# A change to a kernel

A Trainium2 kernel in Tile. Each change is traced through the code before it is run; then its result is given, and at the end why.

## The inputs

From the reference program:

~~~python
D_MODEL = 1024
BATCH = 1
SEQ = 256
DEPTH = 1
DEC_BATCH = 1
DEC_SEQ = 1024
PAST_LEN = 128
N_GROUPS = 4
D_POOL = D_MODEL
D_CONV = D_MODEL
D_FNET = D_MODEL
G_POOL = D_POOL // N_GROUPS
G_FNET = D_FNET // N_GROUPS
POOL_WINDOWS = (2, 4, 8, 16)
CONV_WIDTH = 31
CONV_PAD = CONV_WIDTH // 2
D_FF = 4 * D_MODEL
D_PLE = 256
N_BRANCH = 3
D_IN = D_POOL + 2 * D_CONV + D_FNET + N_BRANCH * D_MODEL
SPLITS = (D_POOL, D_POOL + 2 * D_CONV, D_POOL + 2 * D_CONV + D_FNET)
EPS = 1e-6
kernel_name = "hybrid_pool_conv_fourier_encoder"
_first_inputs = setup_inputs
_narrow_inputs = setup_inputs
~~~

The reference program's inputs, by name, type and shape:

~~~text
x_prompt: float32 [1, 256, 1024]
x_sample: float32 [1, 1024, 1024]
p_prompt: float32 [1, 1, 256, 256]
p_sample: float32 [1, 1, 1024, 256]
norm_mix_g: float32 [1, 1024]
w_in: float32 [1, 1024, 7168]
b_gate: float32 [1, 3072]
pool_w: float32 [1, 4, 256, 256]
pool_scale: float32 [1, 1024]
conv_w: float32 [1, 31, 1024]
conv_b: float32 [1, 1024]
conv_ln_g: float32 [1, 1024]
conv_ln_b: float32 [1, 1024]
conv_out_w: float32 [1, 1024, 1024]
fnet_w: float32 [1, 4, 256, 256]
w_o: float32 [1, 1024, 1024]
norm_ff_g: float32 [1, 1024]
w_ff1: float32 [1, 1024, 4096]
w_ff2: float32 [1, 4096, 1024]
norm_ple_g: float32 [1, 1024]
w_ple_gate: float32 [1, 1024, 1024]
w_ple_proj: float32 [1, 256, 1024]
final_norm_g: float32 [1024]
~~~

## The kernel

This version passes the check below. Parts that the changes do not touch are left out, as marked.

~~~python
from collections import deque
import numpy as np
import concourse.bass as bass
import concourse.tile as tile
from concourse import mybir
F32 = mybir.dt.float32
F32R = mybir.dt.float32r
AF = mybir.ActivationFunctionType
ALU = mybir.AluOpType
P = 128
KT = 8
S = 1024
R = 256
T = S + R
SLOT = 1288
WIDE = 1328
GAP = 15
TAPS = 31
# ... lines 19 to 24 stand in the diff
V_GMIX, V_GFF, V_GPLE, V_GFIN, V_BG, V_PS, V_CB, V_LG, V_LB, V_CWT = 0, 8, 16, 24, 32, 56, 64, 72, 80, 88
NV = V_CWT + KT * TAPS
NEDGE = 4 * 40
NCONST = NV + P + 10 + 1 + 4 + NEDGE
class Weights:
    def __init__(self, nc, pool, units):
        self.nc, self.pool, self.units = nc, pool, units
        self.raw, self.split = {}, {}
        self.loaded = self.prepared = self.at = 0
    def load(self, upto, parts=1):
        todo = []
        while self.loaded < min(upto, len(self.units)):
            i = self.loaded
            if self.units[i][1] is not None:
                self.raw[i] = self.pool.tile([P, 1024], F32, tag="wr", bufs=2, name=f"wr{i}")
                for c in range(0, 1024, 1024 // parts):
                    cols = slice(c, c + 1024 // parts)
                    todo.append(lambda t=self.raw[i][:, cols], src=self.units[i][1][:, cols]:
                                self.nc.sync.dma_start(out=t, in_=src))
# ... lines 44 to 53 left out
    def prepare_parts(self, parts):
        raw = self.raw.pop(self.prepared)
        hi, lo = self.operands()
        for c in range(0, 1024, 1024 // parts):
            cols = slice(c, c + 1024 // parts)
# ... lines 59 to 62 left out
    def operands(self):
        i = self.prepared
        self.prepared += 1
        self.split[i] = tuple(self.pool.tile([P, 1024], F32R, tag=t, bufs=3, name=f"{t}{i}") for t in ("wh", "wl"))
        return self.split[i]
    def prepare(self, upto):
        nc = self.nc
        while self.prepared < min(upto, len(self.units)):
            i = self.prepared
            self.load(i + 1)
            raw = self.raw.pop(i)
            eng = self.units[i][0]
            hi, lo = self.operands()
            if eng in "dq":
                nc.vector.tensor_copy(out=hi, in_=raw)
            else:
                nc.scalar.activation(out=hi, in_=raw, func=AF.Copy)
            (nc.gpsimd if eng in "pq" else nc.vector).tensor_tensor(
                out=lo, in0=raw, in1=hi[:, :].bitcast(F32), op=ALU.subtract)
    def next(self, ahead=2, loads=3):
        i = self.at
        self.at += 1
        self.prepare(i + 1 + ahead)
        self.load(i + loads + ahead)
        return self.split.pop(i)
def trunk_tile(tc, nc, a):
    from contextlib import ExitStack
# ... lines 90 to 101 stand in the diff
    count = [0]
    def slot(tag, dt=F32, name="x"):
        count[0] += 1
        cols = WIDE if tag in "vc" else SLOT
        return bp.tile([P, cols], dt, tag=tag, bufs=BUFS[tag], name=f"{name}{count[0]}")
# ... lines 107 to 118 stand in the diff
    o = NV
    ident = cst[:, o:o + P]
    o += P
    mhalf = cst[:, o:o + 10]
    o += 10
    ones_col = cst[:, o:o + 1]
    o += 1
# ... lines 126 to 130 left out
    def vec(base, i):
        return cst[:, base + i:base + i + 1]
    bg = deque()
    def pump(budget):
        while bg and budget > 0:
            try:
                budget -= next(bg[0])
            except StopIteration:
# ... lines 139 to 150 stand in the diff
    TB = tuple((b, b, n) for b, n in NB)
    def mtile(ps, w, xs, wcs, blocks=TB, xo=0, first=True, last=True):
        for j, (x, wc) in enumerate(zip(xs, wcs)):
            passes(ps, w, x, wc, xo, blocks, first and j == 0, last and j == len(xs) - 1)
    def split(src, tag, name, cols=T, lo_tag=None, eng=dve):
        hi = slot(tag, dt=F32R, name=name + "h")
        lo = slot(lo_tag or tag, dt=F32R, name=name + "l")
# ... lines 158 to 163 stand in the diff
        for _ in token_sums(pc, ss, lo, hi):
            pass
        return rsqrt_of(pc, n)
    def token_sums(pc, ss, lo=0, hi=T):
        for j in range((hi - lo) // P):
            pe.matmul(pc[:, j:j + 1], ss[:, lo + j * P:lo + (j + 1) * P], ones_col, start=True, stop=True)
            yield
    def rsqrt_of(pc, n):
        count[0] += 1
        c = cp.tile([P, 10], F32, tag="cmp", bufs=2, name=f"cmp{count[0]}")
        r = cp.tile([P, 10], F32, tag="cmr", bufs=2, name=f"cmr{count[0]}")
        dve.tensor_scalar(out=c[:, :n], in0=pc[:, :n], scalar1=1.0 / 1024.0, scalar2=EPS,
                          op0=ALU.mult, op1=ALU.add)
        pool.tensor_tensor(out=r[:, :n], in0=c[:, :n], in1=mhalf[:, :n], op=ALU.pow)
        return r
    def token_rows(r, dst, lo=0, hi=T, by_dma=True):
        n = (hi - lo) // P
        if by_dma:
            ps = sm_psum()
            pe.matmul(ps[:n, :P], r[:, :n], ident, start=True, stop=True)
            count[0] += 1
            rt = cp.tile([10, P], F32, tag="cmt", bufs=1, name=f"cmt{count[0]}")
            act.activation(out=rt[:n, :], in_=ps[:n, :P], func=AF.Copy)
            d = dp.tile([1, T], F32, tag=f"rt{count[0]}", name=f"d_rt{count[0]}")
            sp.dma_start(out=d[:, lo:hi].rearrange("o (j p) -> (o j) p", p=P), in_=rt[:n, :])
            sp.dma_start(out=dst[:, lo:hi], in_=d[:, lo:hi].to_broadcast([P, hi - lo]))
            return
        for j0 in range(0, n, 4):
            ps = sm_psum()
            m = min(4, n - j0)
            for j in range(m):
                pe.matmul(ps[:, j * P:(j + 1) * P], r[:, j0 + j:j0 + j + 1].to_broadcast([P, P]), ident,
                          start=True, stop=True)
            act.activation(out=dst[:, lo + j0 * P:lo + (j0 + m) * P], in_=ps[:, :m * P], func=AF.Copy)
    def token_stat(ss, dst, by_dma=True):
        token_rows(token_rsqrt(ss), dst, by_dma=by_dma)
    def stat_steps(ss, dst, k0, k1):
        r = []
        return {k0: lambda: r.append(token_rsqrt(ss)), k1: lambda: token_rows(r[0], dst)}
    w_in = a["w_in"]
    folded = [spill(1024, "wf") for _ in range(8)]
    pool_in = [spill(2048, "wp") for _ in range(3)]
    w_fold = a["w_fold"]
    units = [("d", a["w_proj"][0]), ("d", a["w_proj"][1]), ("d", a["w_fnet"][0]), ("d", w_fold[0]), ("d", w_fold[1])]
    units += [("d", a["w_fnet"][1])] + [("p", w_fold[i]) for i in range(2, 6)] + [("q", w_fold[6]), ("q", w_fold[7])] + [(None, None)] * 2
    units += [("p", pool_in[g][:, n * 1024:(n + 1) * 1024]) for g in (2, 1, 0) for n in (1, 0)]
    units += [("a", w_in[24]), ("a", w_in[25])]
    units += [("a", folded[g]) for g in range(4)]
    units += [("a", a["w_sp"])]
    units += [("a", folded[4 + g]) for g in range(4)]
    for i in range(8):
        units += [("a", w_in[8 + i]), ("a", w_in[i])]
        if i < 7:
# ... lines 217 to 231 stand in the diff
        sp.dma_start(out=t[:, :1024], in_=a["w_pool"][b])
        return t
    PARTS = (slice(0, 512), slice(512, T)), (slice(0, T),)
    pt = []
    halves = W.load(1, 2)
    halves[0]()
    for k in range(2):
        t = slot("q", name="pT")
        for cols in PARTS[k]:
            sp.dma_start(out=t[:, cols], in_=a["pT"][k][:, cols])
        pt.append(t)
        if k == 0:
            halves[1]()
    W.load(2)
    F = []
    for k in range(KT):
        t = slot("F", name="xT")
        sp.dma_start(out=t[:, :T], in_=a["xT"][k])
        F.append(t)
    sp.dma_start(out=cst, in_=a["cst"])
    wpr = pool_raw(0, "s")
    W.load(4)
    rb = row_tile("rb")
    proj_d = spill(8 * T, "proj")
    ph, mw_t, mw_d, X = [], [], [], []
    ss = slot("c", name="ss")
    def square(k):
        if k == 0:
            act.activation(out=ss[:, :T], in_=F[k][:, :T], func=AF.Square)
        else:
            sq = slot("v", name="sq")
# ... lines 263 to 267 left out
    def proj(ps, w, i, k, between=None):
# ... lines 269 to 275 left out
        sp.dma_start(out=proj_d[:, i * T:(i + 1) * T], in_=prj.pop(i)[:, :T])
# ... lines 277 to 291 left out
        for src, h, l, n in ((pm_[:, :512], t[:, :512], t[:, 512:1024], 512),
                             (ps_[:4], mid[0][:4, g * 256:(g + 1) * 256], mid[1][:4, g * 256:(g + 1) * 256], 256)):
# ... lines 294 to 305 left out
    def fold_step(g, h, eng=act):
        w, m = W.next(0, 1), wp[g // 2]
        ps = mm_psum()
# ... lines 309 to 314 left out
        src = ps[:, :1024].rearrange("p (k n j) -> p n k j", n=2, k=4)
        cols = slice(h * 512, (h + 1) * 512)
# ... lines 317 to 332 left out
        sp.dma_start(out=pool_in[g].rearrange("p (n x) -> p n x", n=2)[:, :, cols],
                     in_=st[:, :1024].rearrange("p (n x) -> p n x", n=2))
# ... lines 335 to 338 left out
        hi = slot("R", dt=F32R, name="xnh")
        xnh.append(hi)
        return act.activation(out=hi[:, :T], in_=F[k][:, :T], func=AF.Copy)
    def xn_lo(k, eng=dve):
        lo = slot("R", dt=F32R, name="xnl")
# ... lines 344 to 346 left out
    E = mybir.EngineType
    with tc.manual_schedule(engines={E.PE, E.DVE, E.Activation, E.Pool}):
        steps = W.prepare_parts(2)
# ... lines 350 to 356 left out
        for _ in steps:
# ... lines 358 to 360 left out
        wp = [pool_slots(), None]
        W.prepare(2)
        w = W.next(0, 1)
        pss = [mm_psum(), mm_psum()]
        for k, blocks, inner in ((0, TB[:1], 1), (0, TB[1:], 1), (1, TB, 0)):
            (wh, wl), (xh, xl) = w, ph[k]
            order = [(j, n) for j in range(3) for n in range(2)]
            if not inner:
                order.sort(key=lambda jn: jn[1])
            for j, n in order:
                ww, xx = ((wh, xh), (wl, xh), (wh, xl))[j]
                wc = k * 512 + n * P
# ... lines 373 to 393 left out
        ps = proj_tile(4)
# ... lines 395 to 401 left out
        wp[1] = pool_slots()
# ... lines 403 to 406 left out
        ps = mm_psum()
# ... lines 408 to 410 left out
        ps = mm_psum()
# ... lines 412 to 472 left out
        last = xn_hi(7), xn_lo(7)
# ... lines 474 to 507 left out
    def pooled(i, u):
        win = 1 + i // 2
        e = edge[:, (win - 1) * 40:win * 40]
        s, lo, hi = u, 0, 1304
        bufs = [slot("c", name="w1"), slot("c", name="w2")]
# ... lines 513 to 523 left out
        for c0, c1, e0 in ((8, 16, 0), (1024, 1048, 8), (1288, 1296, 32)):
            dve.tensor_tensor(out=s[:, c0:c1], in0=s[:, c0:c1], in1=e[:, e0:e0 + c1 - c0], op=ALU.mult)
        r = bufs[win % 2]
        for c0, n, o0 in ((8, S, 0), (1040, R, S)):
# ... lines 528 to 532 left out
    def pair(xs, blocks=TB, between=()):
        between = dict(between)
        ws = [W.next(), W.next(1)]
        pss = [mm_psum(), mm_psum()]
        for k in range(len(xs) + 2):
            for n in range(2):
                j = k - 2 * n
                if 0 <= j < len(xs):
                    ins = passes(pss[n], ws[n], xs[j], K8[j], 0, blocks, j == 0, j == len(xs) - 1)
            if k in between:
                with tc.issue_after(ins.ins):
                    between[k]()
        return pss
    inside = {}
    def single():
        w = W.next()
        ps = mm_psum()
        for j in range(KT):
            ins = passes(ps, w, X[j], K8[j], 0, TB, j == 0, j == KT - 1)
            if j in inside:
                with tc.issue_after(ins.ins):
                    inside.pop(j)()
        return ps
    def up_evac(i, ps):
        u = slot("v", name="up")
        for c0, c1 in ((0, 8), (1032, 1040), (1296, 1304)):
# ... lines 559 to 564 left out
        ps = single()
# ... lines 566 to 570 left out
    Z = []
# ... lines 572 to 586 left out
    for i, ps in enumerate(pss_u):
# ... lines 588 to 592 left out
        ps = single()
# ... lines 594 to 611 left out
        for po, xo, n in blocks:
# ... lines 613 to 625 left out
        ps = mm_psum()
        mtile(ps, w, Z, K8, EB)
        u_evac(("e", g), ps, EB, EW)
    wh, wl = W.next()
    dve.tensor_copy(out=wh.rearrange("p (k j) -> p k j", k=KT)[:, :, 4:8],
                    in_=f32(wl.rearrange("p (k j) -> p k j", k=KT)[:, :, 0:4]))
    ps = mm_psum()
# ... lines 633 to 640 left out
        ps = mm_psum()
        mtile(ps, w, Z, K8, OB, xo=EW)
# ... lines 643 to 688 left out
    SW, waiting, free = [], deque(), []
    def swish_splits():
        while free and waiting:
            SW.append(split(C[waiting.popleft()], "R", "sw"))
            yield 1.4
    def layernorm():
# ... lines 695 to 703 left out
        ss = slot("v", name="lss")
        for i in range(8):
# ... lines 706 to 710 left out
            else:
                sq = slot("c", name="lsq")
# ... lines 713 to 715 left out
        rb = row_tile("rb")
# ... lines 717 to 719 left out
        for i in range(8):
# ... lines 721 to 728 left out
            waiting.append(i)
            yield from swish_splits()
    for i in range(8):
        pg = single()
# ... lines 733 to 737 left out
        for c0, c1 in ((0, 8), (520, 527), (655, HV), (HV, HV + 7), (HV + 519, HV + 527), (HV + 655, 2 * HV)):
# ... lines 739 to 755 left out
    def reload(d, tag="s", name="rl", cols=T, dt=F32):
        t = slot(tag, dt=dt, name=name)
        (pool if dt == F32R else sp).dma_start(out=t[:, :cols], in_=d)
        return t
    X = SW
    M = [None] * 8
# ... lines 762 to 795 left out
        for j, pair in enumerate(PAIRS):
# ... lines 797 to 814 left out
    def last_tokens(g, loc, ps):
# ... lines 816 to 826 left out
        last = loc["last"] = cp.tile([P, 8], F32, tag="last", bufs=2, name=f"last{count[0]}")
# ... lines 828 to 837 left out
        eng.tensor_tensor(out=y[:, :T], in0=y[:, :T], in1=gt[:, :T], op=ALU.mult)
# ... lines 839 to 842 left out
    def position_dft(m, loc):
        g, ct = divmod(m, 2)
        gt = reload(gate_d[16 + m])
        ps = mm_psum()
# ... lines 847 to 872 left out
        add = [loc[g]["last"][:, 4 * ct + n:4 * ct + n + 1] for n in range(4)]
# ... lines 874 to 886 left out
    steps = [("conv", 0), ("conv", 1)] + [("pool", 0), ("pool", 1)]
# ... lines 888 to 893 left out
    loc = [{} for _ in range(4)]
    ahead = deque(step_load(*s) for s in steps[:2])
    for n, (kind, m) in enumerate(steps):
        if n + 2 < len(steps):
            ahead.append(step_load(*steps[n + 2]))
        now = ahead.popleft()
        if kind == "pool":
            pool_out(m, *now)
            continue
# ... lines 903 to 907 left out
        if m == 7:
            first = channel_dft(0, loc[0])
            inside.update({0: lambda: (usp_load(), dft_load(0, "R")),
                           1: lambda: dft_load(1, "R"),
                           2: lambda: (dft_load(2, "R"), dft_load(3, "R"))})
            inside.update({k: lambda: next(first) for k in range(4, KT)})
        if m == 0:
            pss = pair(X)
# ... lines 916 to 922 stand in the diff
            pass
        dve.tensor_tensor(out=now[:, :T], in0=ps[:, :T], in1=now[:, :T], op=ALU.mult)
        gated.append((7, now))
        for g in range(3):
            if g < 2:
                m_load(g + 2)
            pos = [position_dft(2 * g + ct, loc) for ct in range(2)]
            chan = channel_dft(g + 1, loc[g + 1])
            for c in "0000C00C1C011C+1C111":
                if c == "+":
                    gate_mult(pool)
                    gate_add()
                else:
                    next(chan if c == "C" else pos[int(c)])
# ... lines 937 to 943 stand in the diff
                gate_add()
# ... lines 945 to 1064 stand in the diff
                             in_=proj_d.rearrange("p (k t) -> p k t", t=T)[:, 4 * h:4 * h + 4, S:T])
    with tc.manual_schedule(engines={E.PE, E.DVE, E.Activation, E.Pool}):
# ... lines 1067 to 1073 stand in the diff
            return t[:, (n % 4) * R:(n % 4 + 1) * R]
        def gate_a(n):
            t = quarter(tk, n)
            dve.tensor_tensor(out=t, in0=pss[n][:, :R], in1=rb2[:, S:T], op=ALU.mult)
            act.activation(out=t, in_=t, func=AF.Sigmoid)
        def gate_b(n):
            i = order[n]
            t = quarter(tk, n)
            h = H[i][:, S:T]
            dve.tensor_tensor(out=t, in0=t, in1=quarter(pj2[i // 4], i), op=ALU.mult)
            dve.tensor_tensor(out=h, in0=h, in1=t, op=ALU.add)
        def gate_c(n, eng, between=lambda: None):
            i = order[n]
            h = H[i][:, S:T]
            sq = wk[:, (1 + n % 4) * R:(2 + n % 4) * R] if n else fs2
            act.activation(out=sq, in_=h, func=AF.Square)
            between()
            if n:
                eng.tensor_tensor(out=fs2, in0=fs2, in1=sq, op=ALU.add)
            act.activation(out=quarter(hy[i // 4], i), in_=h, func=AF.Copy, scale=vec(V_GFIN, i))
        def out_first(i, eng):
            y = H[i][:, :S]
            if eng is dve:
                dve.scalar_tensor_tensor(out=y, in0=y, scalar=vec(V_GFIN, i), in1=rb[:, :S],
                                         op0=ALU.mult, op1=ALU.mult)
            else:
                eng.tensor_tensor(out=y, in0=y, in1=rb[:, :S], op=ALU.mult)
            sp.dma_start(out=a["yT"][i][:, :S], in_=y)
        by_dve = {4: (0, 1), 5: (2,), 6: (3,)}
        by_pool = {4: (4,), 7: (5,)}
        base = W.at
        for n, i in enumerate(order):
            w = kept[i] if i in kept else W.next(0, 1)
            if n == 3:
                r = token_rsqrt(fs, 0, S)
                W.prepare(base + 3)
            if n == 4:
# ... lines 1111 to 1117 stand in the diff
                gate_c(m, pool)
            for k in by_dve.get(n, ()):
                out_first(k, dve)
            if n < 2:
                next(steps)
            if n == 7:
                gate_b(6)
# ... lines 1125 to 1128 left out
            if n == 1:
                next(steps, None)
            if n == 0:
                W.load_into([slot("s", name="wr") for _ in range(2)])
            for k in by_pool.get(n, ()):
                out_first(k, pool)
            if n != 2:
                W.prepare(base + n + 1)
            if 0 < n < 3:
                k = 3 + n
                act.activation(out=H[k][:, :S], in_=H[k][:, :S], func=AF.Copy, scale=vec(V_GFIN, k))
# ... lines 1140 to 1144 left out
        token_rows(r, rb, S, T, by_dma=False)
# ... lines 1146 to 1182 left out
    hi = _round12(t)
# ... lines 1184 to 1189 left out
def _edge_table():
# ... lines 1191 to 1202 left out
    return out.reshape(1, 160)
def _layout(i):
    f = np.float32
    def unit(w, m):
        return w.reshape(KT, P, m, P).transpose(2, 1, 0, 3).reshape(m, P, KT * P)
    out = {}
    out["xT"] = np.ascontiguousarray(np.concatenate([i["x_sample"][0], i["x_prompt"][0]], 0).T).reshape(KT, P, T)
    out["pT"] = np.ascontiguousarray(np.concatenate([i["p_sample"][0, 0], i["p_prompt"][0, 0]], 0).T).reshape(2, P, T)
    w = i["w_in"][0]
    wf = w[:, 3 * 1024:4 * 1024]
    cols = []
    mid = np.zeros((1024, P), f)
    for g in range(4):
        b = wf[:, g * 256:(g + 1) * 256]
        fold = np.zeros((1024, P), f)
        fold[:, 1:] = b[:, :128:-1]
        mid[:, g] = b[:, 128]
        cols += [b[:, :128], fold]
    out["w_in"] = unit(np.concatenate([w[:, 1024:3 * 1024]] + cols + [w[:, 4 * 1024:]], 1), 48)
    out["w_fold"] = w[:, :1024].reshape(2, 512, 4, 2, P).transpose(2, 0, 4, 3, 1).reshape(8, P, 1024)
    out["w_sp"] = unit(mid, 1)[0]
    out["w_conv"] = unit(i["conv_out_w"][0], 8)
# ... lines 1225 to 1231 stand in the diff
    def cols_of(v, n):
        return v.reshape(n, P).T
    cst = [cols_of(i[n], m) for n, m in (
        ("norm_mix_g", 8), ("norm_ff_g", 8), ("norm_ple_g", 8), ("final_norm_g", 8), ("b_gate", 24),
        ("pool_scale", 8), ("conv_b", 8), ("conv_ln_g", 8), ("conv_ln_b", 8))]
    cst.append(i["conv_w"][0].reshape(TAPS, KT, P).transpose(2, 1, 0).reshape(P, KT * TAPS))
    cst += [np.eye(P, dtype=f), np.full((P, 10), -0.5, f), np.ones((P, 1), f),
# ... lines 1239 to 1242 left out
    return {k: np.ascontiguousarray(v, dtype=f) for k, v in out.items()}
def kernel(**inputs):
    import concourse.bacc as bacc
    from concourse.bass_utils import run_bass_kernel_spmd
    arrays = _layout({k: np.asarray(v) for k, v in inputs.items()})
    nc = bacc.Bacc("TRN2", target_bir_lowering=False, num_devices=1)
    aps = {k: nc.dram_tensor(f"in_{k}", v.shape, F32, kind="ExternalInput").ap() for k, v in arrays.items()}
    aps["yT"] = nc.dram_tensor("out_yT", (KT, P, T), F32, kind="ExternalOutput").ap()
    with tile.TileContext(nc) as tc:
        trunk_tile(tc, nc, aps)
    res = run_bass_kernel_spmd(nc, [{f"in_{k}": v for k, v in arrays.items()}], core_ids=[0])
    y = res.results[0]["out_yT"].reshape(1024, T)
    return (np.ascontiguousarray(y[:, S:].T).reshape(1, R, 1024), np.ascontiguousarray(y[:, :S].T).reshape(1, S, 1024))
~~~

## The check

Each version is built for the chip and then run in the instruction-level simulator with its race detector on. The run must end, and the outputs must be finite and agree with the reference within bounds. A version can fail by a data race, a semaphore race, a deadlock, NaN or inf, wrong values, a read of memory that it has not written, or a refusal by the build. The simulator fills memory that was never written with NaN and refuses most reads of bytes that still belong to an earlier tile. Tile gives a tile its slot at its first write; tiles of one tag take their slots in the order in which the code first writes them, while other ready work may be reordered; a deadlock over slots is found when the kernel is built.

## Change 1, to the kernel above

~~~diff
--- before.py
+++ after.py
@@ -19,6 +19,8 @@
 HT = (TAPS + 1) // 2
 HV = 664
 HC = 648
+NH = T // 2
+HB = ((0, 0, 320), (512, 320, 320))
 NB = ((0, 512), (512, 512), (1024, 256))
 EW, OW = 642, 638
 EPS = 1e-6
@@ -90,12 +92,20 @@
     with ExitStack() as ctx:
         _trunk(ctx, tc, nc, a)
 def _trunk(ctx, tc, nc, a):
+    from contextlib import ExitStack
     cp = ctx.enter_context(tc.tile_pool(name="const", bufs=1))
     wp = ctx.enter_context(tc.tile_pool(name="wts", bufs=2))
     bp = ctx.enter_context(tc.tile_pool(name="big", bufs=1))
     dp = ctx.enter_context(tc.tile_pool(name="spill", bufs=1, space=bass.MemoryType.DRAM))
-    pm = ctx.enter_context(tc.tile_pool(name="pm", bufs=2, space=bass.MemoryType.PSUM))
-    pq = ctx.enter_context(tc.tile_pool(name="pq", bufs=2, space=bass.MemoryType.PSUM))
+    psum = {}
+    def psum_pools(stack, n, **pools):
+        psum.clear()
+        for name, (banks, bufs) in pools.items():
+            pool_ = stack.enter_context(tc.tile_pool(name=f"{name}{n}", bufs=bufs, space=bass.MemoryType.PSUM,
+                                                     reuse_waits="tile"))
+            psum[name] = pool_, banks
+    stage_psum = ExitStack()
+    psum_pools(stage_psum, 0, mm=(3, 2), sm=(1, 2))
     ctx.enter_context(tc.manual_schedule(engines={mybir.EngineType.SP}))
     dve, act, pe, pool, sp = nc.vector, nc.scalar, nc.tensor, nc.gpsimd, nc.sync
     BUFS = dict(R=16, F=8, v=2, c=2, q=2, s=3)
@@ -107,12 +117,14 @@
     def spill(cols, name):
         count[0] += 1
         return dp.tile([P, cols], F32, tag=f"{name}{count[0]}", name=f"d_{name}{count[0]}")
+    def psum_tile(tag):
+        count[0] += 1
+        pool_, banks = psum[tag]
+        return pool_.tile([P, 512 * banks], F32, tag=tag, name=f"{tag}{count[0]}")
     def mm_psum():
-        count[0] += 1
-        return pm.tile([P, 1536], F32, tag="mm", name=f"mm{count[0]}")
+        return psum_tile("mm")
     def sm_psum():
-        count[0] += 1
-        return pq.tile([P, 512], F32, tag="sm", name=f"sm{count[0]}")
+        return psum_tile("sm")
     def f32(ap):
         return ap.bitcast(F32)
     cst = cp.tile([P, NCONST], F32, name="cst")
@@ -139,12 +151,12 @@
                 bg.popleft()
     def drain():
         pump(1e9)
-    def passes(ps, w, x, wc, xo, blocks, first, last, between=None):
+    def passes(ps, w, x, wc, xo, blocks, first, last, between=None, resumed=False):
         (wh, wl), (xh, xl) = w, x
         for n, (ww, xx) in enumerate(((wh, xh), (wh, xl), (wl, xh))):
             for po, xb, size in blocks:
                 ins = pe.matmul(ps[:, po:po + size], ww[:, wc:wc + P], xx[:, xo + xb:xo + xb + size],
-                                start=first and n == 0, stop=last and n == 2)
+                                start=first and n == 0, stop=last and n == 2, skip_group_check=resumed)
                 if between:
                     next(between, None)
         return ins
@@ -158,6 +170,16 @@
         act.activation(out=hi[:, :cols], in_=src[:, :cols], func=AF.Copy)
         eng.tensor_tensor(out=lo[:, :cols], in0=src[:, :cols], in1=f32(hi[:, :cols]), op=ALU.subtract)
         return hi, lo
+    def half_operand(src, tag, name, eng=dve):
+        t = slot(tag, dt=F32R, name=name)
+        hi, lo = t[:, :NH], t[:, NH:2 * NH]
+        act.activation(out=hi, in_=src, func=AF.Copy)
+        eng.tensor_tensor(out=lo, in0=src, in1=f32(hi), op=ALU.subtract)
+        return hi, lo
+    def by_blocks(x):
+        return x.rearrange("p (b c) -> p b c", c=NH // 2)
+    def half_of(ps):
+        return ps[:, :1024].rearrange("p (b c) -> p b c", c=512)[:, :, :NH // 2]
     def token_rsqrt(ss, lo=0, hi=T):
         n = (hi - lo) // P
         pc = sm_psum()
@@ -217,15 +239,12 @@
             units += [("a", w_in[26 + 2 * i]), ("a", w_in[27 + 2 * i])]
     units += [("a", w_in[40 + i]) for i in range(8)]
     units += [("d", a["w_conv"][i]) for i in range(8)]
-    units += [("d", a["w_o"][i]) for i in range(8)]
-    for j in range(8):
-        units += [("d", a["w_ff1"][4 * j + i]) for i in range(4)]
-        units += [("d", a["w_ff2"][4 * j + i]) for i in range(4)]
-    units += [("q", a["w_gate"][i]) for i in range(8)] + [("p", a["w_gate"][i]) for i in range(5)]
+    units += [("a", a["w_o"][i]) for _ in range(2) for i in range(8)]
     def row_tile(name):
         count[0] += 1
         return cp.tile([P, T], F32, tag="rb", bufs=1, name=f"{name}_{count[0]}")
-    W = Weights(nc, wp, units)
+    wpool = wp
+    W = Weights(nc, wpool, units)
     K8 = [k * P for k in range(KT)]
     def pool_raw(b, tag):
         t = slot(tag, name="wpr")
@@ -916,7 +935,9 @@
         ps = pss[m] if m < 2 else single()
         if m < 7:
             conv_out(m, ps, now)
-    X = []
+    MG = [[None] * KT, [None] * KT]
+    def merged_split(k, half, eng=dve):
+        MG[half][k] = half_operand(M[k][:, half * NH:half * NH + NH], "R", "mg", eng)
     bs = row_tile("bs")
     with tc.manual_schedule(engines={E.PE, E.DVE, E.Activation, E.Pool}):
         for _ in first:
@@ -937,7 +958,9 @@
             for _ in chan:
                 pass
             if g == 2:
-                X += [split(M[k], "R", "mg", eng=(dve, pool)[k]) for k in range(2)]
+                for k in range(2):
+                    for half in range(2):
+                        merged_split(k, half, (dve, pool)[k])
             next(pos[1])
             gate_mult(pool)
             if g < 2:
@@ -945,120 +968,389 @@
         pos = [position_dft(6 + ct, loc) for ct in range(2)]
         for _ in range(6):
             next(pos[0])
-        X += [split(M[2], "R", "mg")]
+        merged_split(2, 0)
+        merged_split(2, 1)
         gate_add()
         next(pos[0])
         gate_mult(pool)
         for _ in range(6):
             next(pos[1])
-        X += [split(M[3], "R", "mg")]
+        merged_split(3, 0)
+        merged_split(3, 1)
         gate_add()
         next(pos[1])
         gate_mult(pool)
         for k in range(4, KT):
             if k > 5:
                 gate_add()
-            X.append(split(M[k], "R", "mg"))
+            merged_split(k, 0)
+        for k in range(4, KT):
+            merged_split(k, 1)
     H = [None] * 8
-    ss = None
-    def square_sum(i, ss, h, lo=0, hi=T, tag="v", sq_tag="q"):
-        if ss is None:
-            ss = slot(tag, name="hss")
-            act.activation(out=ss[:, lo:hi], in_=h[:, lo:hi], func=AF.Square)
-        else:
-            sq = slot(sq_tag, name="hsq")
-            act.activation(out=sq[:, lo:hi], in_=h[:, lo:hi], func=AF.Square)
-            dve.tensor_tensor(out=ss[:, lo:hi], in0=ss[:, lo:hi], in1=sq[:, lo:hi], op=ALU.add)
-        return ss
-    def scaled_split(h, g, name):
-        hi = slot("R", dt=F32R, name=name + "h")
-        lo = slot("R", dt=F32R, name=name + "l")
-        act.activation(out=hi[:, :T], in_=h[:, :T], func=AF.Copy, scale=g)
-        dve.scalar_tensor_tensor(out=lo[:, :T], in0=h[:, :T], scalar=g, in1=f32(hi[:, :T]),
-                                 op0=ALU.mult, op1=ALU.subtract)
-        return hi, lo
-    def h_evac(i, ps):
-        nonlocal ss
-        x = reload(a["xT"][i])
-        H[i] = slot("F", name="h")
-        dve.tensor_tensor(out=H[i][:, :T], in0=ps[:, :T], in1=x[:, :T], op=ALU.add)
-        ss = square_sum(i, ss, H[i])
-    for i, ps in enumerate(pair(X)):
-        h_evac(i, ps)
-    for i in range(2, 8):
-        h_evac(i, single())
-    X = [scaled_split(H[k], vec(V_GFF, k), "hn") for k in range(KT)]
-    rb = row_tile("rb")
-    stat = stat_steps(ss, rb, 2, 4)
-    ss = None
-    XP = []
-    for j in range(8):
-        hid = []
-        pss = pair(X, between=stat) if j == 0 else []
-        for i in range(4):
-            if j == 0 and i < 2:
-                ps = pss[i]
+    HALF = (slice(0, NH), slice(NH, T))
+    h_d = [spill(T, "h") for _ in range(KT)]
+    def half_square(ss, h, half, first):
+        cols = HALF[half]
+        if first:
+            act.activation(out=ss[:, cols], in_=h[:, cols], func=AF.Square)
+            return
+        sq = slot("q", name="hsq")
+        act.activation(out=sq[:, :NH], in_=h[:, cols], func=AF.Square)
+        dve.tensor_tensor(out=ss[:, cols], in0=ss[:, cols], in1=sq[:, :NH], op=ALU.add)
+    def residual(i, half):
+        x = slot("s", name="x")
+        sp.dma_start(out=x[:, :NH], in_=a["xT"][i][:, HALF[half]])
+        return x
+    def h_evac(i, half, ps, x):
+        cols = HALF[half]
+        if half == 0:
+            H[i] = slot("F", name="h")
+        dve.tensor_tensor(out=by_blocks(H[i][:, cols]), in0=half_of(ps), in1=by_blocks(x[:, :NH]), op=ALU.add)
+        act.dma_start(out=h_d[i][:, cols], in_=H[i][:, cols])
+        half_square(ss, H[i], half, i == 0)
+    def normed(k, half):
+        cols = HALF[half]
+        dve.scalar_tensor_tensor(out=H[k][:, cols], in0=H[k][:, cols], scalar=vec(V_GFF, k), in1=rb[:, cols],
+                                 op0=ALU.mult, op1=ALU.mult)
+    OPS = {n: [None] * 4 for n in ("B11", "B21", "B22", "T1", "T2", "T3", "T4")}
+    ss = slot("c", name="hss")
+    with tc.manual_schedule(engines={E.PE}):
+        for half in range(2):
+            pss, ws, xs = [], [], []
+            for i in range(8):
+                xs.append(residual(i, half))
+                if i < 2:
+                    ws.append(W.next())
+                    pss.append(mm_psum())
+                    if i == 0:
+                        continue
+                    for k in range(10):
+                        for n in range(2):
+                            j = k - 2 * n
+                            if 0 <= j < KT:
+                                passes(pss[n], ws[n], MG[half][j], K8[j], 0, HB, j == 0, j == KT - 1)
+                    for n in range(2):
+                        h_evac(n, half, pss[n], xs[n])
+                else:
+                    w = W.next()
+                    ps = mm_psum()
+                    for j in range(KT):
+                        passes(ps, w, MG[half][j], K8[j], 0, HB, j == 0, j == KT - 1)
+                    h_evac(i, half, ps, xs[i])
+                if half and i == 1:
+                    rb = row_tile("rb")
+                    r = token_rsqrt(ss, 0, NH)
+                if half and i == 2:
+                    token_rows(r, rb, 0, NH)
+                if half and i >= 3:
+                    for k in {3: (0, 4), 4: (1, 5), 5: (2, 6), 6: (3, 7)}.get(i, ()):
+                        normed(k, 0)
+                        OPS["B21" if k > 3 else "B11"][k % 4] = half_operand(H[k][:, HALF[0]], "R", "xn")
+        stage_psum.close()
+        stage_psum = ExitStack()
+        psum_pools(stage_psum, 1, z=(2, 4))
+        z_psum = lambda: psum_tile("z")
+        t_d = {n: spill(16 * NH, n.lower()) for n in OPS}
+        ring = [0]
+        def weight_split(src):
+            ring[0] += 1
+            t = wpool.tile([P, 1024], F32R, tag=("wh", "wl")[ring[0] % 2], bufs=3, name=f"wx{ring[0]}")
+            hi, lo = t[:, :512], t[:, 512:]
+            act.activation(out=hi, in_=src, func=AF.Copy)
+            dve.tensor_tensor(out=lo, in0=src, in1=f32(hi), op=ALU.subtract)
+            return hi, lo
+        def pair_raw(i):
+            if i == 0:
+                r = [slot("v", name="wr") for _ in range(2)]
             else:
-                ps = single()
-            t = slot("s", name="ff")
-            dve.scalar_tensor_tensor(out=t[:, :T], in0=ps[:, :T], scalar=0.0, in1=rb, op0=ALU.max, op1=ALU.mult)
-            act.activation(out=t[:, :T], in_=t[:, :T], func=AF.Square)
-            hi = slot(("v", "v", "c", "c")[i], dt=F32R, name="hh")
-            lo = slot(("q", "q", "s", "s")[i], dt=F32R, name="hl")
-            act.activation(out=hi[:, :T], in_=t[:, :T], func=AF.Copy)
-            dve.tensor_tensor(out=lo[:, :T], in0=t[:, :T], in1=f32(hi[:, :T]), op=ALU.subtract)
-            hid.append((hi, lo))
-        for q in range(4):
-            w = W.next()
-            pss2 = [mm_psum(), mm_psum()]
-            for ks in ((0, 1), (2, 3)) if q == 0 else ((0, 1, 2, 3),):
-                for n in range(2):
-                    mtile(pss2[n], w, [hid[k] for k in ks], [k * 256 + n * P for k in ks],
-                          first=ks[0] == 0, last=ks[-1] == 3)
+                count[0] += 1
+                r = [wpool.tile([P, 1024], F32, tag="wr", bufs=2, name=f"wr{count[0]}_{n}") for n in range(2)]
             for n in range(2):
-                h = H[2 * q + n]
-                dve.tensor_tensor(out=h[:, :T], in0=h[:, :T], in1=pss2[n][:, :T], op=ALU.add)
-                if j == 7:
-                    XP.append(scaled_split(h, vec(V_GPLE, 2 * q + n), "hp"))
-                    ss = square_sum(2 * q + n, ss, h, tag="s", sq_tag="R" if q < 3 else "q")
+                sp.dma_start(out=r[n][:, :1024], in_=a["w_ff1"][i + 16 * n])
+            return [r[n // 2][:, (n % 2) * 512:(n % 2 + 1) * 512] for n in range(4)]
+        def add(out, x, y, op=ALU.add):
+            dve.tensor_tensor(out=out, in0=x, in1=y, op=op)
+        def pair_weights(i):
+            a11, a12, a21, a22 = pair_raw(i)
+            w = {}
+            def make(n):
+                if n == "P1":
+                    w[n] = weight_split(a11)
+                elif n == "P2":
+                    w[n] = weight_split(a12)
+                elif n == "P5":
+                    add(a21, a21, a22)
+                    w[n] = weight_split(a21)
+                    add(a11, a21, a11, ALU.subtract)
+                    add(a21, a22, a11, ALU.subtract)
+                elif n == "P6":
+                    w[n] = weight_split(a11)
+                elif n == "P7":
+                    w[n] = weight_split(a21)
+                elif n == "P3":
+                    add(a12, a12, a11, ALU.subtract)
+                    w[n] = weight_split(a12)
+                else:
+                    w[n] = weight_split(a22)
+                return w[n]
+            return make
+        SECOND = {"P1": "B11", "P2": "B21", "P3": "B22", "P4": "T4", "P5": "T1", "P6": "T2", "P7": "T3"}
+        OPEN = ("P1", "P2", "P5")
+        sequence = [(int(s[1]), "P" + s[0]) for s in "10 20 11 21 50 60 51 70 61 30 71 40 31 41".split()]
+        sequence += [(i, n) for i in range(2, 16) for n in ("P1", "P5", "P6", "P2", "P7", "P3", "P4")]
+        makers, made = {}, deque()
+        prepared = 0
+        def prepare(upto):
+            nonlocal prepared
+            while prepared < min(upto, len(sequence)):
+                i, n = sequence[prepared]
+                if i not in makers:
+                    makers[i] = pair_weights(i)
+                made.append(makers[i](n))
+                prepared += 1
+        Z, S_, out_x, out_y = {}, {}, {}, {}
+        def square_relu(out, x):
+            dve.scalar_tensor_tensor(out=out, in0=x, scalar=0.0, in1=x, op0=ALU.max, op1=ALU.mult)
+        def keep(n, i, x):
+            sp.dma_start(out=t_d[n][:, i * NH:(i + 1) * NH], in_=x)
+        def evacuate(i, n):
+            z = Z[i, "P5" if n in ("P5", "P3") else "P2" if n == "P2" else "P1"]
+            if n == "P1":
+                out_x[i] = slot("s", name="hx")
+                act.activation(out=by_blocks(out_x[i][:, :NH]), in_=half_of(z), func=AF.Copy)
+            elif n == "P2":
+                x = out_x[i][:, :NH]
+                add(by_blocks(x), half_of(z), by_blocks(x))
+                square_relu(x, x)
+                keep("B11", i, x)
+            elif n == "P5":
+                out_y[i] = slot("q" if i % 2 else "s", name="hy")
+                act.activation(out=by_blocks(out_y[i][:, :NH]), in_=half_of(z), func=AF.Copy)
+            elif n == "P6":
+                act.activation(out=by_blocks(out_x[i][:, NH:T]), in_=half_of(z), func=AF.Copy)
+            elif n == "P7":
+                y = out_y[i][:, :NH]
+                add(by_blocks(y), half_of(z), by_blocks(y))
+                square_relu(y, y)
+                keep("B22", i, y)
+            elif n == "P3":
+                x = out_x[i][:, NH:T]
+                add(by_blocks(x), half_of(z), by_blocks(x))
+                square_relu(x, x)
+            else:
+                b11, b12, b22, b21 = (t[:, c] for t in (out_x[i], out_y[i]) for c in HALF)
+                act.activation(out=by_blocks(b21), in_=half_of(z), func=AF.Relu)
+                act.activation(out=b21, in_=b21, func=AF.Square)
+                t = slot("F", name="ht")
+                t1, t2 = t[:, :NH], t[:, NH:T]
+                add(t1, b12, b11, ALU.subtract)
+                keep("T1", i, t1)
+                add(b12, b22, b12, ALU.subtract)
+                keep("T3", i, b12)
+                add(t2, b22, t1, ALU.subtract)
+                keep("T2", i, t2)
+                keep("B21", i, b21)
+                add(b11, b21, t2, ALU.subtract)
+                keep("T4", i, b11)
+        def product(i, n, w, between=()):
+            if n in OPEN:
+                Z[i, n] = z_psum()
+            z = Z[i, "P5" if n in ("P5", "P3") else "P2" if n == "P2" else "P1"]
+            for k in range(4):
+                passes(z, w, OPS[SECOND[n]][k], k * P, 0, HB, n in OPEN and k == 0, k == 3, resumed=n not in OPEN)
+                if k in between:
+                    between[k]()
+            evacuate(i, n)
+        def second_sums():
+            nonlocal stat_ps, r
+            stat_ps = z_psum()
+            for _ in token_sums(stat_ps, ss, NH, T):
+                pass
+            r = rsqrt_of(stat_ps, 5)
+        def second_rows():
+            for j in range(5):
+                c = 512 + j * P if j < 4 else P
+                pe.matmul(stat_ps[:, c:c + P], r[:, j:j + 1].to_broadcast([P, P]), ident, start=True, stop=True)
+            act.activation(out=rb[:, NH:NH + 512], in_=stat_ps[:, 512:1024], func=AF.Copy)
+            act.activation(out=rb[:, NH + 512:T], in_=stat_ps[:, P:2 * P], func=AF.Copy)
+            q = [(H[k][:, :NH], H[k][:, NH:T], H[k + 4][:, :NH], H[k + 4][:, NH:T]) for k in range(4)]
+            for k in range(4):
+                normed(k, 1)
+                b11, b12, b21, b22 = q[k]
+                add(b11, b12, b11, ALU.subtract)
+                OPS["T1"][k] = half_operand(b11, "R", "xn")
+            for k in range(4):
+                normed(k + 4, 1)
+                b11, b12, b21, b22 = q[k]
+                add(b11, b22, b11, ALU.subtract)
+                OPS["T2"][k] = half_operand(b11, "R", "xn")
+            for k in range(4):
+                b11, b12, b21, b22 = q[k]
+                add(b12, b22, b12, ALU.subtract)
+                OPS["T3"][k] = half_operand(b12, "v" if k < 2 else "c", "xn")
+                add(b21, b21, b11, ALU.subtract)
+            for k in range(4):
+                OPS["B22"][k] = half_operand(q[k][3], "F", "xn")
+            for k in range(4):
+                OPS["T4"][k] = half_operand(q[k][2], "F" if k else "q", "xn")
+        stat_ps = None
+        AHEAD = 5
+        for at, (i, n) in enumerate(sequence):
+            prepare(at + 1 + AHEAD)
+            hooks = {0: {3: second_sums}, 1: {2: second_rows}}.get(at, {})
+            product(i, n, made.popleft(), hooks)
+        SUMS = (("P1", "B11", 0, 0), ("P6", "T2", 0, 1), ("P7", "T3", 1, 1), ("P4", "T4", 1, 0),
+                ("P2", "B21", 0, 0), ("P5", "T1", 1, 1), ("P3", "B22", 0, 1))
+        S2, S3 = {}, {}
+        steps2 = [(p, tp) for p in range(7) for tp in range(8)]
+        def block(i, j, tp, tag="wr"):
+            count[0] += 1
+            if tag == "wr":
+                t = wpool.tile([P, 1024], F32, tag="wr", bufs=2, name=f"wr{count[0]}")
+            else:
+                t = slot(tag, name="wr")[:, :1024]
+            sp.dma_start(out=t, in_=a["w_ff2"][(i * 2 + j) * 8 + tp])
+            return t
+        raws2, ops2 = deque(), deque()
+        def load2(n):
+            p, tp = steps2[n]
+            name, second = SUMS[p][:2]
+            raw = {}
+            raw["t"] = slot("s", name="tr")
+            sp.dma_start(out=raw["t"][:, :T], in_=t_d[second][:, tp * T:(tp + 1) * T])
+            if name == "P1":
+                raw["a"] = block(0, 0, tp)
+                raw["b"] = block(1, 0, tp, "q")
+            elif name != "P7":
+                raw["a"] = block(*{"P6": (1, 1), "P4": (1, 1), "P2": (0, 1), "P5": (0, 0), "P3": (0, 1)}[name], tp)
+            raws2.append(raw)
+        def prepare2(n):
+            p, tp = steps2[n]
+            name = SUMS[p][0]
+            raw = raws2.popleft()
+            x = [half_operand(raw["t"][:, c], "vc"[n % 2], "tx") for c in HALF]
+            w = raw.get("a")
+            if name == "P1":
+                t = S3[tp] = slot("R", name="s3")
+                add(t[:, :1024], w, raw["b"], ALU.subtract)
+            elif name == "P6":
+                t = S2[tp] = slot("R", name="s2")
+                add(t[:, :1024], w, S3[tp][:, :1024], ALU.subtract)
+                w = t[:, :1024]
+            elif name == "P7":
+                w = S3.pop(tp)[:, :1024]
+            elif name == "P5":
+                add(w, S2[tp][:, :1024], w)
+            elif name == "P3":
+                add(w, w, S2.pop(tp)[:, :1024], ALU.subtract)
+            count[0] += 1
+            hi, lo = (wpool.tile([P, 1024], F32R, tag=t, bufs=3, name=f"{t}f{count[0]}") for t in ("wh", "wl"))
+            act.activation(out=hi, in_=w, func=AF.Copy)
+            dve.tensor_tensor(out=lo, in0=w, in1=f32(hi), op=ALU.subtract)
+            ops2.append((x, (hi, lo)))
+        loaded2 = prepared2 = 0
+        ss = slot("q", name="hss")
+        XP = [[None] * KT, [None] * KT]
+        def scaled_half(k, half):
+            t = slot("R", dt=F32R, name="hp")
+            hi, lo = t[:, :NH], t[:, NH:T]
+            h, g = H[k][:, HALF[half]], vec(V_GPLE, k)
+            act.activation(out=hi, in_=h, func=AF.Copy, scale=g)
+            dve.scalar_tensor_tensor(out=lo, in0=h, scalar=g, in1=f32(hi), op0=ALU.mult, op1=ALU.subtract)
+            XP[half][k] = hi, lo
+        for n, (p, tp) in enumerate(steps2):
+            name, _, oh, th = SUMS[p]
+            while loaded2 < min(n + 3, len(steps2)):
+                load2(loaded2)
+                loaded2 += 1
+            while prepared2 < min(n + 2, len(steps2)):
+                prepare2(prepared2)
+                prepared2 += 1
+            if p == 0 and 1 < tp < 6:
+                for k in (2 * tp - 4, 2 * tp - 3):
+                    H[k] = slot("F", name="h")
+                    sp.dma_start(out=H[k][:, :T], in_=h_d[k])
+            x, w = ops2.popleft()
+            if tp == 0 and name in OPEN:
+                Z = [z_psum() for _ in range(4)]
+            for m in range(4):
+                for t in range(2):
+                    passes(Z[m], w, x[t], t * 512 + m * P, 0, HB, tp == 0 and t == 0 and name in OPEN,
+                           tp == 7 and t == 1, resumed=name not in OPEN)
+                if tp == 7:
+                    h = by_blocks(H[4 * oh + m][:, HALF[th]])
+                    add(h, half_of(Z[m]), h)
+                    if name in ("P2", "P5", "P3"):
+                        half_square(ss, H[4 * oh + m], th, (name, m) == ("P5", 0))
+            if p == 4 and tp == 7:
+                for k in range(4, KT):
+                    half_square(ss, H[k], 0, False)
+            if p == 5 and tp < 4:
+                scaled_half(tp, 0)
+                scaled_half(4 + tp, 0)
+            if p == 6 and tp < 4:
+                scaled_half(4 + tp, 1)
+        for k in range(4):
+            scaled_half(k, 1)
+        stage_psum.close()
+    psum_pools(ctx, 2, mm=(3, 2), sm=(1, 2))
+    units = [("q", a["w_gate"][i]) for i in (0, 1, 2, 3, 4, 5, 6, 7, 0, 1)]
+    W = Weights(nc, wpool, units + [("p", a["w_gate"][i]) for i in range(2, 7)])
     rb2 = slot("v", name="rb2")
-    stat = stat_steps(ss, rb2, 2, 4)
     kept = {}
-    fs = None
-    def first_gate(i, ps, pj):
-        nonlocal fs
+    fs = slot("q", name="fs")
+    def gate_product(ps, w, blocks):
+        for k in range(KT):
+            for n, (wn, xn) in enumerate(((0, 0), (0, 1), (1, 0))):
+                for po, half, xo, size in blocks:
+                    pe.matmul(ps[:, po:po + size], w[wn][:, K8[k]:K8[k] + P], XP[half][k][xn][:, xo:xo + size],
+                              start=k == 0 and n == 0, stop=k == KT - 1 and n == 2)
+    def first_gate(i, ps, pj, blocks, lo, hi):
         t = slot("s", name="pg")
-        for po, xo, m in TB[:2]:
-            dve.tensor_tensor(out=t[:, xo:xo + m], in0=ps[:, po:po + m], in1=rb2[:, xo:xo + m], op=ALU.mult)
-        act.activation(out=t[:, :S], in_=t[:, :S], func=AF.Sigmoid)
+        for po, half, xo, m in blocks:
+            c = half * NH + xo
+            dve.tensor_tensor(out=t[:, c:c + m], in0=ps[:, po:po + m], in1=rb2[:, c:c + m], op=ALU.mult)
+        act.activation(out=t[:, lo:hi], in_=t[:, lo:hi], func=AF.Sigmoid)
         yield
-        dve.tensor_tensor(out=t[:, :S], in0=t[:, :S], in1=pj[:, :S], op=ALU.mult)
-        dve.tensor_tensor(out=H[i][:, :S], in0=H[i][:, :S], in1=t[:, :S], op=ALU.add)
+        dve.tensor_tensor(out=t[:, lo:hi], in0=t[:, lo:hi], in1=pj[:, lo:hi], op=ALU.mult)
+        dve.tensor_tensor(out=H[i][:, lo:hi], in0=H[i][:, lo:hi], in1=t[:, lo:hi], op=ALU.add)
         yield
+        fresh = [c for c in ((lo, min(hi, NH)), (max(lo, NH), hi)) if c[0] < c[1] and started.isdisjoint({c[1]})]
+        for c0, c1 in fresh:
+            started.add(c1)
+            act.activation(out=fs[:, c0:c1], in_=H[i][:, c0:c1], func=AF.Square)
+        rest = [c for c in ((lo, min(hi, NH)), (max(lo, NH), hi)) if c[0] < c[1] and c not in fresh]
+        if not rest:
+            yield
+            return
+        lo, hi = rest[0][0], rest[-1][1]
         sq = slot("q", name="hsq")
-        act.activation(out=sq[:, :S], in_=H[i][:, :S], func=AF.Square)
+        act.activation(out=sq[:, lo:hi], in_=H[i][:, lo:hi], func=AF.Square)
         yield
-        if fs is None:
-            fs = sq
-        else:
-            dve.tensor_tensor(out=fs[:, :S], in0=fs[:, :S], in1=sq[:, :S], op=ALU.add)
-    pss = pair(XP, TB[:2], stat)
-    for i in range(8):
+        dve.tensor_tensor(out=fs[:, lo:hi], in0=fs[:, lo:hi], in1=sq[:, lo:hi], op=ALU.add)
+    started = set()
+    A_, B_ = ((0, 0, 0, 320), (512, 0, 320, 320)), ((1024, 1, 0, S - NH),)
+    turns = [(i, A_, 0, NH) for i in range(2)] + [(i, A_ + B_, 0, S) for i in range(2, 8)]
+    turns += [(i, B_, NH, S) for i in range(2)]
+    halves = []
+    for n, (i, blocks, lo, hi) in enumerate(turns):
         pj = slot("s", name="pj")
-        act.dma_start(out=pj[:, :S], in_=proj_d[:, i * T:i * T + S])
-        if i < 2:
-            ps = pss[i]
-        else:
-            w = W.next() if i < 7 else W.next(0, 4)
-            if i > 4:
-                kept[i] = w
-            ps = mm_psum()
-            mtile(ps, w, XP, K8, TB[:2])
-        steps = first_gate(i, ps, pj)
-        if i < 7:
+        act.dma_start(out=pj[:, lo:hi], in_=proj_d[:, i * T + lo:i * T + hi])
+        last = n == len(turns) - 1
+        w = W.next(0, 4) if last else W.next()
+        if n > 6:
+            kept[i] = w
+        ps = mm_psum()
+        gate_product(ps, w, blocks)
+        if n == 0:
+            token_rows(token_rsqrt(ss, 0, NH), rb2, 0, NH)
+        if n == 1:
+            token_rows(token_rsqrt(ss, NH, T), rb2, NH, T)
+        steps = first_gate(i, ps, pj, blocks, lo, hi)
+        if not last:
             for _ in steps:
                 pass
-        if i == 3:
+        if n == 3:
             pj2 = [slot("c", name="pj") for _ in range(2)]
             for h in range(2):
                 sp.dma_start(out=pj2[h][:, :4 * R].rearrange("p (k t) -> p k t", t=R),
@@ -1067,7 +1359,7 @@
         next(steps)
         wk = slot("v", name="wk")
         tk = slot("s", name="tk")
-        order = (7, 6, 5, 0, 1, 2, 3, 4)
+        order = (1, 0, 7, 2, 3, 4, 5, 6)
         fs2 = wk[:, :R]
         pss = {}
         def quarter(t, n):
@@ -1111,7 +1403,7 @@
                 hy = [slot("q", name="hy") for _ in range(2)]
                 token_rows(r, rb, 0, S, by_dma=False)
             pss[n] = mm_psum()
-            mtile(pss[n], w, XP, K8, ((0, S, R),))
+            gate_product(pss[n], w, ((0, 1, S - NH, R),))
             if n > 1:
                 gate_b(n - 2)
             for m in {4: (0, 1)}.get(n, (n - 3,) if n > 4 else ()):
@@ -1225,7 +1517,7 @@
     out["w_o"] = unit(i["w_o"][0], 8)
     out["w_ff1"] = unit(i["w_ff1"][0], 32)
     out["w_gate"] = unit(i["w_ple_gate"][0], 8)
-    out["w_ff2"] = i["w_ff2"][0].reshape(8, 4, P, 4, 256).transpose(0, 3, 2, 1, 4).reshape(32, P, 1024)
+    out["w_ff2"] = i["w_ff2"][0].reshape(2, 8, 2, P, 2, 512).transpose(4, 0, 1, 3, 2, 5).reshape(32, P, 1024)
     out["w_proj"] = i["w_ple_proj"][0].reshape(2, P, 2, 512).transpose(2, 1, 0, 3).reshape(2, P, 1024)
     for name, src in (("w_pool", i["pool_w"][0]), ("w_fnet", i["fnet_w"][0])):
         out[name] = src.reshape(2, 2, 2, P, 256).transpose(0, 3, 1, 2, 4).reshape(2, P, 1024)
~~~

### Trace

1. The diff, hunk by hunk.
   - Constants: `NH` = 640, and `HB` = two 320-column blocks at PSUM columns 0 and 512.
   - PSUM: pools staged as mm 3x2 + sm 1x2 banks, then z 2x4, then mm/sm again.
   - `passes` gains `resumed`. New helpers are `half_operand`, `by_blocks`, `half_of`.
   - Units: `w_o` is listed twice. FF and gate units are removed, and a second `Weights` serves the gate.
   - `X` becomes `MG`, 16 R tiles each holding hi and lo of 640 columns.
   - The residual, FF1 and FF2 are rewritten as seven products over 2x2 blocks, with DRAM spills `t_d` and `h_d`.
   - The sum tile `ss` is first a "c" tile, then a "q" tile.
   - The first gate becomes ten turns using `gate_product`. `order` changes, and so does the `w_ff2` layout.

2. PSUM banks. Stage 0 takes 3·2 + 1·2 = 8, stage 1 takes 2·4 = 8, stage 2 takes 8. `HB` gives [0,320) and [512,832), one bank each. `start` falls on the first pass of k = 0 in each bank. The Trainium skill's PSUM page says a first matmul clears the bits of its whole bank; no second group shares a bank here, so a resumed P6, P7 or P4 adds onto P1. This closes.

3. Weight slots in the residual. `ws.append(W.next())` runs twice with ahead=2, so the second call prepares a fourth unit against `bufs=3`, before unit 0's matmuls in code order. Does it block? Only PE and SP are in manual order. The ACT write of unit 3 waits for unit 0's matmuls, and those need MG, unit 0 and, since PE's written order puts some of unit 1's matmuls among them, unit 1, which is prepared earlier. SP then waits for unit 3's raw tile, and PE on unit 0 needs nothing later from SP. No cycle.

4. R slots. MG takes 16. B11 and B21 (8) come after half 0's matmuls, T1 and T2 (8) after half 1's. That totals 16.

5. v, c, F and q slots. Pair 0's raw tiles hold both "v" slots until item 11 (P4 of pair 0) is split. T3[0..1] also wants "v", first needed at item 7. With `AHEAD = 5`, item 11 is prepared at at=6 and its ring slot needs only item 5's product, which uses T2. So T3 gets its slots before item 7 is due. F: B22 takes four and T4 three, with `ht` as the eighth. H[0..3] are dead after T3 and T2 are used; T4[0] in "q" frees H[4]. No cycle shows.

6. z slots: P1_0, `stat_ps`, P2_0, P1_1, then P2_1 waits for `stat_ps`, read in `second_rows` inside P2_0. Next P5_0 takes P2_0's slot and P5_1 takes P2_1's. At most four are live.

7. Algebra of FF1. `add(a21, a21, a22)` gives S1, `a21 - a11` gives S2, and `a22 - a11` gives A11-A21. P3 uses A12-S2. T4 is B21-T2, so P4 adds. Evacuations: P1+P2 is C11; P1+P6 kept, plus P5+P3, is C12; P1+P6+P7+P5 is C22; the Z after P4 is C21. The signs agree.

8. Algebra and layout of FF2. S3 = A11-A21, S2 = A22-S3, S1 = S2+A11, then A12-S2. The `w_ff2` axes come out as (out half, hidden half, tp, P, t, 512), matching `(i * 2 + j) * 8 + tp` and column `t * 512 + m * P`. `t_d` at tp·1280 holds hidden tiles 2tp and 2tp+1. Destinations (0,0), (0,1), (1,1), (1,0), (0,0), (1,1), (0,1) are right. Raw slots: at n = 0 three loads are issued on two "wr" buffers; the third waits for prepare2(0), which needs no later SP load.

9. The moved sum. `ss = slot("q", name="hss")` creates a new tile before the FF2 loop; no write accompanies it. Who writes ss[:, 0:640] first? The only calls are `half_square(ss, H[4 * oh + m], th, (name, m) == ("P5", 0))` and, after P2, `half_square(ss, H[k], 0, False)`.
   - p = 0..3 (P1, P6, P7, P4): not in the tuple `("P2", "P5", "P3")`, so no call.
   - p = 4, tp = 7, P2, m = 0, th = 0: `("P2", 0) == ("P5", 0)` is False. `first` is False, so the code writes `sq` and then runs `in0=ss[:, cols]` over columns 0..639.
   - P2, m = 1..3, and k = 4..7: False again, half 0.
   - p = 5, P5, m = 0, th = 1: True, but `HALF[1]` covers only columns 640..1279.
   - p = 6, P3, th = 1: adds onto a half that was initialised.

   So columns 0..639 of this tile never get a plain write.

10. Could another line fill them? The earlier `hss` in "c" was initialised with `i == 0` for both halves, but it is a different tile. No memset of the new one appears in the replaced hunk, which is printed whole from the residual to `rb2`. The "q" slots last held `hsq`, T4[0], `hy` and the `block(1, 0, tp, "q")` tiles, so the bytes behind `ss` belong to an earlier tile. The in-place add is both the first write and a read. This stays open: it is a read of memory not written under that name.

11. Later consumers: `token_rows(token_rsqrt(ss, 0, NH), rb2, 0, NH)` would turn this into wrong gate rows, but the refused read at P2 tp = 7 comes first. R slots for XP: eight at P5 on freed S3 slots, then four at P3 while S2 pops ahead, then four; this fits. In `first_gate`, `fs` starts each half through `started`: turn 0 writes [0,640) and turn 2 writes [640,1024) at its first visit, so that sum is initialised.

12. Weighing. Slots, banks, signs and layout close on the printed lines. The uninitialised half of `ss` follows from constant Python comparisons, so it happens on every schedule. The forecast is a refusal at the DVE add of P2, m = 0, which reads bytes never written under the new "q" tile and still holding another tile's data. Wrong values would be the result only if that read were let through.

Verdict before the run: it reads memory that it has not written, or goes out of bounds (chance of passing: 4 in 100).

### Result

The version read memory that it had not written, or went out of bounds.

~~~text
RuntimeError: Attempt to read data for sbuf tensor hss748_12443 (id: 897) accessed memory that's potentially conflicting with
  - wr814_12818 (line 116, 
~~~

## Trying a fix

Step 9 found this fault: `hss748` is the "q" sum tile and `wr814`, made at line 116, is likely a `block(1, 0, tp, "q")` tile. The message is cut there. One repair is to make P2's first square a plain write; P5 already starts the second half.

~~~diff
--- before.py
+++ after.py
@@ -1282,5 +1282,5 @@
                     add(h, half_of(Z[m]), h)
                     if name in ("P2", "P5", "P3"):
-                        half_square(ss, H[4 * oh + m], th, (name, m) == ("P5", 0))
+                        half_square(ss, H[4 * oh + m], th, m == 0 and name in ("P2", "P5"))
             if p == 4 and tp == 7:
                 for k in range(4, KT):
~~~

P2 at m = 0 now writes columns 0 to 639 plainly, P5 at m = 0 writes 640 to 1279, and P3 and the `k` loop only add. The sum takes one "q" slot and each `hsq` the other; `fs` takes the second in turn 0, and `ss` is free once turn 1 has read it. The gate turns and final bounds were not reached in the failed run, so a hidden fault there is the remaining risk. Chance of passing: 84 in 100.

The patched version passed the check.

The run passes: the sum in the new tile is now started plainly in both halves, and the gate turns and bounds that the forecast left open hold. It does not test the hunks one by one, and the patched version was not run on a chip. The patch cures the fault with one flag: it adds no wait beyond the tile's own uses, drops the one add of P2's first square (P5's first square was plain already), and keeps the whole change.

## Why change 1 failed

The rule is that the first access to each column half of a new sum tile must be a plain write. It follows from the check and the code: a tile gets its slot at its first write, and an add in place reads before it writes.

Before the change, `if ss is None:` in `square_sum` made the first call write plainly, whatever order fed it, and `ss = None` reset it for the next sum. `half_square` takes a flag from its caller instead. A chip would be harmed too: by the code, stale bytes enter the sum of squares behind `rb2` for the first 640 tokens (not run).

The trace in hindsight. The forecast was right. Step 9 decided it by evaluating the flag for each product, and step 10 excluded any other writer.

Two side statements are false. Step 1 counts the residual among the parts rewritten as seven products, but the code computes it with plain `w_o` products, one column half at a time; FF1 and FF2 use the seven products. Step 5: "Pair 0's raw tiles hold both "v" slots until item 11". The tile with `a11` and `a12` is last read for P3 of pair 0, item 9; only the `a21`/`a22` tile is held to item 11. Its finding of no cycle stands.

The failed run already settled that the kernel builds, so no slot deadlock as doubted in steps 3, 5, 6 and 8. The pass of the patched version bears out the signs of steps 7 and 8 and the `fs` start of step 11.

To carry over. When a running sum gets a new tile and the products that feed it come in a new order, evaluate the first-write flag for each column half in that order: the first call on each half must be the plain write, unless an earlier plain write, such as a memset of zero, has already filled that half.
